# A change to a kernel

A Trainium2 kernel in raw Bass. Each change is traced through the code before it is run; then its result is given, and at the end why.

## The inputs

From the reference program:

~~~python
D_MODEL = 1024
BATCH = 1
SEQ = 1024
DEPTH = 1
DEC_BATCH = 8
DEC_SEQ = 1
PAST_LEN = 8192
PAGE_SIZE = 128
CHUNK = 128
A_WIDTH = D_MODEL
A_HEADS = 8
A_HEAD_DIM = A_WIDTH // A_HEADS
B_WIDTH = D_MODEL
B_GROUPS = 8
CONV_W = 3
FFN_HIDDEN = ((8 * D_MODEL // 3 + 255) // 256) * 256
EPS = 1e-6
IN_COLS = 2 * A_WIDTH + 3 * B_WIDTH + 2 * D_MODEL
SPLITS = (A_WIDTH, 2 * A_WIDTH, 2 * A_WIDTH + B_WIDTH, 2 * A_WIDTH + 2 * B_WIDTH,
          2 * A_WIDTH + 3 * B_WIDTH, 2 * A_WIDTH + 3 * B_WIDTH + D_MODEL)
kernel_name = "hybrid_sgu_shortconv_decoder_step"
_drawn_inputs = setup_inputs
def setup_inputs(seed: int = 0) -> dict:
    key = jax.random.key(seed)
    ks = jax.random.split(key, 24)
    f32 = jnp.float32
    nrm = lambda k, shape, s: (jax.random.normal(k, shape, f32) * s)
    gain = lambda k, shape: (1.0 + 0.05 * jax.random.normal(k, shape, f32))
    return {
        "x_prompt": nrm(ks[0], (BATCH, SEQ, D_MODEL), 1.0),
        "x_sample": nrm(ks[1], (DEC_BATCH, DEC_SEQ, D_MODEL), 1.0),
        "state_conv": nrm(ks[2], (DEPTH, DEC_BATCH, CONV_W - 1, B_WIDTH), 0.5),
        "mix_pre_g": gain(ks[3], (DEPTH, D_MODEL)),
        "mix_post_g": gain(ks[4], (DEPTH, D_MODEL)),
        "w_in": nrm(ks[5], (DEPTH, D_MODEL, IN_COLS), D_MODEL ** -0.5),
        "sgu_ln_g": gain(ks[6], (DEPTH, A_WIDTH)),
        "sgu_ln_b": nrm(ks[7], (DEPTH, A_WIDTH), 0.02),
        "w_s": nrm(ks[8], (DEPTH, A_HEADS, CHUNK, CHUNK), CHUNK ** -0.5),
        "b_s": 1.0 + nrm(ks[9], (DEPTH, A_HEADS, CHUNK), 0.1),
        "conv_w": nrm(ks[10], (DEPTH, CONV_W, B_WIDTH), CONV_W ** -0.5),
        "w_a_out": nrm(ks[11], (DEPTH, A_WIDTH, D_MODEL), A_WIDTH ** -0.5),
        "w_b_out": nrm(ks[12], (DEPTH, B_WIDTH, D_MODEL), B_WIDTH ** -0.5),
        "w_o": nrm(ks[13], (DEPTH, D_MODEL, D_MODEL), D_MODEL ** -0.5),
        "ffn_pre_g": gain(ks[14], (DEPTH, D_MODEL)),
        "ffn_post_g": gain(ks[15], (DEPTH, D_MODEL)),
        "w_gate": nrm(ks[16], (DEPTH, D_MODEL, FFN_HIDDEN), D_MODEL ** -0.5),
        "w_up": nrm(ks[17], (DEPTH, D_MODEL, FFN_HIDDEN), D_MODEL ** -0.5),
        "w_down": nrm(ks[18], (DEPTH, FFN_HIDDEN, D_MODEL), FFN_HIDDEN ** -0.5),
    }
def setup_inputs(seed=0):
    import zlib
    import numpy as np
    out = dict(_drawn_inputs(seed))
    spreads = {}
    factors = {'sgu_ln_b': 2.875}
    for name, (base, spread) in spreads.items():
        noise = np.random.default_rng([zlib.crc32(name.encode()), seed]).standard_normal(out[name].shape)
        drawn = base * np.exp(spread * noise) if base else spread * noise
        out[name] = __import__('jax').numpy.asarray(drawn.astype(out[name].dtype))
    for name, factor in factors.items():
        out[name] = (out[name] * factor).astype(out[name].dtype)
    return out
~~~

## The kernel

This version passes the check below. Parts that the changes do not touch are left out, as marked.

~~~python
from contextlib import ExitStack
import numpy as np
import concourse.bass as bass
from concourse import mybir
D = 1024
SEQ = 1024
NS = 8
KT = D // 128
FFN = 2816
EPS = 1e-6
CS = 258
CP = 260
# ... lines 13 to 19 left out
SLOT_A = [7, 5, 6, 0, 4, 1, 2, 3]
# ... lines 21 to 43 left out
for r, (b, _) in enumerate(RUNS):
# ... lines 45 to 61 left out
def used(b, pos):
# ... lines 63 to 65 left out
    return done(run, max(i for i, n in enumerate(QORDER[b]) if n // 2 == pos // 2))
# ... lines 67 to 76 left out
    return used(b - 1, places(b - 1).index(place))
def lo_at(b, pos):
    return HI_AT[b] + 1 + (pos if b in QORDER else LO_ORDER.index(pos))
def kps(b):
    n = max(b - B_D, 0) // MP
    return K_FIRST[n + 1] - K_FIRST[n] if b >= B_D else MP
def ht_set(j):
    return (1, 0)[j] if j < 2 else j
def slots_of(b):
    return SLOTS_A if b < B_B else SLOTS_B
def quarter_slot(b, q):
    return SLOT_A[q] if b < B_B else q + 4
T_HI = (5, 4, 6, 0, 7, 1, 2, 3)
V_TILES = [8, 0, 1, 2, 3, 4, 5, 6, 7]
HT_ORDER = (0, 2, 1, 3)
# ... lines 92 to 97 stand in the diff
P_OUT, P_CONV, P_LN = 0, KT, 4 * KT
P_ROWS = 5 * KT
def build(nc, x_prompt, x_sample, state_conv, mix_pre_g, mix_post_g, w_in, sgu_ln_g, sgu_ln_b, w_s,
          b_s, conv_w, w_a_out, w_b_out, w_o, ffn_pre_g, ffn_post_g, w_gate, w_up, w_down,
          y_prompt, y_sample, conv_prompt, conv_sample, v_sample):
    f32, f32r, i32 = mybir.dt.float32, mybir.dt.float32r, mybir.dt.int32
    ALU, ACT = mybir.AluOpType, mybir.ActivationFunctionType
    MUL, ADD, SUB = ALU.mult, ALU.add, ALU.subtract
    AX = mybir.AxisListType.X
    x1_dram = nc.dram_tensor("x1_dram", [9, 128, D], f32, kind="Internal").ap()
    ob_dram = nc.dram_tensor("ob_dram", [4, 128, 2, MP, CS], f32, kind="Internal").ap()
    ra_dram = nc.dram_tensor("ra_dram", [MP, 128, 4, 2, CS], f32, kind="Internal").ap()
    rb_dram = nc.dram_tensor("rb_dram", [MP, 128, 4, 2, CS], f32, kind="Internal").ap()
    hid_dram = nc.dram_tensor("hid_dram", [4, 3, 128, 2, MP, CS], f32, kind="Internal").ap()
    ht_dram = nc.dram_tensor("ht_dram", [4, 3, 128, 2, MP, CS], f32, kind="Internal").ap()
    ctx = ExitStack()
    with ctx:
        def sem(name):
            return ctx.enter_context(nc.semaphore(name))
        place = [(nc.sbuf_base + 31) // 32 * 32]
        def at(name, offset, shape, dt=f32):
            return nc.alloc_sbuf_tensor_at(name, shape, dt, offset=offset)
# ... lines 120 to 128 left out
        sa_at = take(2080)
# ... lines 130 to 149 left out
        post_gain, on_rows = q[:, :, 0, 0:256], q[:, :, 1, 0:256]
        pre2_gain = at("pre2_gain", ring_at + 6 * 2048, [128, 8, 512])[:, 0::7]
        x1n_rows = at("x1n_rows", sb_at, [128, D])
        s_a = at("s_a", sa_at, [128, 2, CS])
        s_bc = at("s_bc", sb_at, [128, 2, 2, CS])
        s_b, s_c = s_bc[:, 0], s_bc[:, 1]
        x_rows = [at(f"x_rows{n}", ring_at + 4096 * n, [128, D]) for n in range(2)]
        x_norm = [at(f"x_norm{n}", ring_at + 4096 * (2 + n), [128, D]) for n in range(2)]
        pre_gain = at("pre_gain", ring_at + 4096 * 4, [128, D])
        ws_rows = at("ws_rows", ring_at + 4096 * 5, [128, D])
        hist_rows = at("hist_rows", ring_at + 4096 * 6, [128, D])
        ln_g = at("ln_g", stage_at[1], [128, D])
        ln_b = at("ln_b", stage_at[1] + 4096, [128, D])
        v_smp = at("v_smp", q_at, [128, D])
        ws_t = at("ws_t", q_at + 4 * CS * 4, [128, D])
# ... lines 165 to 170 stand in the diff
        ident = at("ident", take(512), [128, 128])
        ones = at("ones", take(512), [128, 128])
        par = at("par", take(P_ROWS * 4), [128, P_ROWS])
        hist_at = take(512)
        hist = at("hist", hist_at, [128, KT, 2, NS])
        f_smp = at("f_smp", hist_at, [128, KT, NS])
        sum_smp = at("sum_smp", hist_at + 256, [128, NS])
        tail_at = take(320)
        tail = at("tail", tail_at, [128, 2 + NS, KT])
        small = at("small", take(192), [128, 48])
        assert place[0] <= nc.sbuf_usable_end, (place[0], nc.sbuf_usable_end)
        eps, warm = small[:, 46:47], small[:, 47:48]
        ps = ctx.enter_context(nc.psum_tensor("ps", [128, 8, 512], f32))
        def reg(r, gs):
            return ps[:, 2 * r + gs.start:2 * r + gs.stop, 0:CS]
        def slot(s, part, gs=both, kp=slice(0, MP)):
            return tp[:, s, part, gs, kp, 0:CS]
        def slot_f(s, part, gs=both, kp=slice(0, MP)):
            return tp_f[s][:, part, gs, kp, 0:CS]
        def slot_v(s, part, gs=both, kp=slice(0, MP)):
            return slot(s, part, gs, kp).bitcast(f32)
        def bank_pair(b, n=128):
            return ps[:, b:b + 2, :].rearrange("p a (k c) -> p (a k) c", c=128)[:, :, 0:n]
        def quarter(n, k_odd, m_odd):
            return stage[n][:, k_odd::2, 128 * m_odd:128 * m_odd + 128]
        def piece(s, part, gg):
            return tp_f[s][:, part, gg].rearrange("p k c -> p (k c)")[:, 0:D]
        def ring(t, b, pos, kp=MP):
            return t[:, places(b)[pos], 0:128 * kp].rearrange("p (k c) -> p k c", c=128)
        def home(t):
            tb = t // 2
            return tb % 2, tb // 2, 128 * (t % 2)
# ... lines 203 to 207 left out
        y_rows = [piece(5, u // 2, u % 2) for u in range(4)] + [t[:, :] for t in x1_late] \
            + [piece(6, part, 0) for part in range(2)] + [piece(7, 0, 0)]
# ... lines 210 to 230 left out
        w_o_hi, w_o_lo, w_o_raw = [None] * KT, [None] * KT, [None] * KT
        stage_r = at("stage_r", stage_at[0], [128, 2, D], f32r)
        stage_f = at("stage_f", stage_at[0], [128, 2, D])
        w_o_hi[0], w_o_lo[0], w_o_raw[0] = stage_r[:, 0, :], stage_r[:, 1, :], stage_f[:, 1, :]
        for m, p in O_RING.items():
            w_o_hi[m], w_o_lo[m], w_o_raw[m] = (t[:, p:p + 2, :].rearrange("p a c -> p (a c)") for t in (ring_hi, ring_lo, ring_f))
        for m, s in O_SLOT.items():
            w_o_hi[m], w_o_lo[m], w_o_raw[m] = (t.rearrange("p k c -> p (k c)")[:, 0:D]
                                                for t in (tp[:, s, 0, 1], tp[:, s, 1, 1], tp_f[s][:, 1, 1]))
        def w_ring(b, pos, kp=MP):
            if b != B_F:
                hi, lo = ring_hi[:, places(b)[pos]], ring_lo[:, places(b)[pos]]
            else:
                hi, lo = (tp[:, 2 + pos // 2, part, 0].rearrange("p k c -> p (k c)")[:, 512 * (pos % 2):512 * (pos % 2) + 512]
                          for part in range(2))
# ... lines 246 to 300 left out
        h_hi, h_lo = sem("h_hi"), sem("h_lo")
        o_in = [sem(f"o_in{m}") for m in range(KT)]
        o_hi, o_lo = sem("o_hi"), sem("o_lo")
        o_full, o_sq, o_scaled, o_packed = sem("o_full"), sem("o_sq"), sem("o_scaled"), sem("o_packed")
# ... lines 305 to 316 left out
        def rows_of(t):
            return 128 if t < 8 else NS
        @block.tensor
        def _(pe):
            def three(outs, w_h, w_l, x_h, x_l, first, last):
                ins = None
                for n, (w, x) in enumerate(((w_h, x_h), (w_h, x_l), (w_l, x_h))):
                    for o, xc in zip(outs, x):
                        ins = pe.matmul(o, w, xc, start=first and n == 0, stop=last and n == 2)
                return ins
            def turn_norm(i):
                rows = rows_of(V_TILES[i])
# ... lines 329 to 331 left out
                for k in range(KT):
                    at_k = k ^ 1 if i else k
                    ins = pe.transpose(ps[:, xn_bank(i) + k // 4, 128 * (at_k % 4):128 * (at_k % 4) + rows],
                                       x_norm[i % 2][0:rows, 128 * k:128 * k + 128], ident[0:rows, 0:rows])
                ins.then_inc(norm_turned, 1)
            def v_tile(i):
# ... lines 338 to 341 left out
                for k in range(KT):
# ... lines 343 to 346 left out
                    if t == 8:
                        x_h, x_l = smp_hi[:, k, :], smp_lo[:, k, :]
                    else:
                        b, gg, off = home(t)
                        x_h, x_l = (tp[:, SLOT_A[2 * (k % 2) + b], part, gg, k // 2, off:off + 128] for part in range(2))
                    outs = [ps[0:rows_of(t), 2 * (i % 2) + n, :] for n in range(2)]
                    w_h, w_l = ([w[:, k, 512 * n:512 * n + 512] for n in range(2)] for w in (wv_hi_t, wv_lo_t))
                    ins = three(outs, x_h, x_l, w_h, w_l, k == 0, k == KT - 1)
                ins.then_inc(v_full, 1)
            def turn_consts():
# ... lines 357 to 360 left out
                pe.transpose(ps[:, 4, 0:P_ROWS], par_rows[:, :], ident[0:P_ROWS, 0:P_ROWS])
                for k in range(KT):
                    pe.transpose(ps[:, 4, 128 + 16 * k:144 + 16 * k], hist_rows[0:2 * NS, 128 * k:128 * k + 128],
                                 ident[0:2 * NS, 0:2 * NS])
                for k in range(KT):
                    pe.transpose(ps[:, 5, NS * k:NS * k + NS], v_smp[0:NS, 128 * k:128 * k + 128], ident[0:NS, 0:NS])
                for h in range(KT):
                    ins = pe.transpose(ps[:, 6 + h // 4, 128 * (h % 4):128 * (h % 4) + 128],
                                       ws_rows[:, 128 * h:128 * h + 128], ident[:, :])
                ins.then_inc(const_turned, 1)
            def turn_bias():
                pe.wait_ge(const_copied, 3)
                pe.wait_ge(ln_in, 32)
                for h in range(KT):
                    ins = pe.matmul(ps[:, 4 + h // 4, 128 * (h % 4):128 * (h % 4) + 128], ln_b[:, 128 * h:128 * h + 128],
                                    ws_t[:, 128 * h:128 * h + 128], start=True, stop=True)
                ins.then_inc(bias_turned, 1)
            def turn_ident(times):
                for _ in range(times):
                    pe.transpose(ps[:, 0, 0:128], ident[:, :], ident[:, :])
# ... lines 381 to 389 left out
            def mix(m, r):
                for n in range(8):
                    ins = pe.matmul(ps[:, 2 * r + n // 4, 128 * (n % 4):128 * (n % 4) + 128],
                                    gv[:, n, 128 * m:128 * m + 128], ws_t[:, 128 * m:128 * m + 128], start=True, stop=True)
                ins.then_inc(mixed, 1)
            def half(r, i, pair, ready=None):
                b, gs = RUNS[r]
                n = QORDER[b][i]
                outs = [ps[:, 2 * pair + c, 0:CS] for c in range(gs.start, gs.stop)]
                for a in range(2):
                    pos = 2 * (n // 2) + a
                    pe.wait_ge(w_lo, lo_at(b, pos))
                    if ready:
                        pe.wait_ge(*ready(2 * a + n % 2))
                    w_h, w_l = w_ring(b, pos)
                    s = quarter_slot(b, 2 * a + n % 2)
                    for kp in range(kps(b)):
                        ins = three(outs, w_h[:, kp], w_l[:, kp],
                                    *([tp[:, s, part, c, kp, 0:CS] for c in range(gs.start, gs.stop)] for part in range(2)),
# ... lines 409 to 419 left out
            def product(r, p):
# ... lines 421 to 424 left out
                elif p == 5:
                    pe.wait_ge(c11_done, SIDX[r])
                elif p == 6:
                    pe.wait_ge(u1_done, SIDX[r])
                elif RUNS[r - 1][0] != b:
                    bank_free(r - 1, PBANK[p])
                pair, s = PBANK[p], slots_of(b)[p]
                outs = [ps[:, 2 * pair + c, 0:CS] for c in range(gs.start, gs.stop)]
                w_h, w_l = w_ring(b, p)
                for kp in range(kps(b)):
                    ins = three(outs, w_h[:, kp], w_l[:, kp],
                                *([tp[:, s, part, n, kp, 0:CS] for n in range(gs.start, gs.stop)] for part in range(2)),
# ... lines 437 to 477 left out
            for r in range(B_C, B_A):
                for p in range(7):
# ... lines 480 to 482 left out
                    if r == B_RA + 1 and p == 5:
                        pe.wait_ge(tail_ready, KT)
                        pe.wait_ge(c22_done, SIDX[r])
                        pe.transpose(ps[0:(2 + NS) * KT, 2 * W, 0:128], tail[:, :, :].rearrange("p j m -> p (j m)"), ident[:, :]) \
                            .then_inc(tail_turned, 1)
            for i in range(4):
                bank_free(B_A - 1, PLAIN_BANK[i])
                half(B_A, i, PLAIN_BANK[i], lambda q: (a_lo, (2, 1, 3, 4)[q]))
            for r in range(B_A + 1, B_B):
                for p in range(7):
                    if r == B_A + 1 and p in (1, 3, 4, 6):
                        pe.wait_ge(tx_lo, (1, 3, 4, 6).index(p) + 5)
                    product(r, p)
            for r in range(B_B, B_F):
                for i in range(4):
                    bank_free(r - 1, PLAIN_BANK[i])
                    half(r, i, PLAIN_BANK[i], (lambda q: (b_lo, (3, 1, 4, 2)[q])) if r == B_B else None)
            def o_part(i, j, k):
                t, (a, kp) = O_TILES[i], (k % 2, k // 2)
                if i < 2:
# ... lines 503 to 516 stand in the diff
                rows = rows_of(O_TILES[i])
                pe.wait_ge(x1n_ready, i + 1)
                if i:
                    pe.wait_ge(x1n_kept, i)
                for k in range(KT):
                    ins = pe.transpose(ps[:, x1n_banks(i)[k // 4], 128 * (k % 4):128 * (k % 4) + rows],
                                       x1n_rows[0:rows, 128 * k:128 * k + 128], ident[0:rows, 0:rows])
                ins.then_inc(x1n_turned, 1)
            pe.wait_ge(h_lo, 12)
            for j, k in enumerate(O_LOADS):
                for i, pair in ((0, Z), (1, Y)):
                    if j == 0:
                        bank_free(B_F - 1, pair)
                    o_part(i, j, k)
            for i in range(2, 9):
# ... lines 532 to 546 stand in the diff
                if i == 0:
                    pe.wait_ge(o_scaled, 7)
                elif i == 1:
                    pe.wait_ge(x1n_kept, 8)
                else:
                    pe.wait_ge(o_scaled, 6 + i)
                half(r, i, PLAIN_BANK[i], lambda q: (f_lo, (3, 1, 4, 2)[q]))
            turn_x1n(8)
            for i in range(4):
                bank_free(r, PLAIN_BANK[i])
                half(r + 1, i, PLAIN_BANK[i])
            pe.wait_ge(x1n_kept, 9)
            for i in range(4):
                half(r + 2, i, PLAIN_BANK[i], lambda q: (f_lo, (7, 5, 8, 6)[q]))
            for i in range(4):
# ... lines 562 to 577 left out
            def y_total(gg):
                pe.wait_ge(y_added, (14, 18)[gg])
                for n in range(4 + gg):
                    b, _, cols = y_tile(4 * gg + min(n, 3))
                    ins = pe.matmul(ps[:, 6 + gg, n:n + 1], ysum(b)[:, gg, cols], ones[:, 0:1], start=True, stop=True)
                if gg:
                    pe.wait_ge(y_packed, 1)
                    ins = pe.matmul(ps[0:NS, 7, 4:5], sum_smp[:, :], ones[:, 0:1], start=True, stop=True)
                ins.then_inc(y_sum, 1)
            def turn_y(v, u):
# ... lines 588 to 598 left out
                for k in range(4):
                    ins = pe.transpose(ps[0:rows, y_bank(v), 128 * k:128 * k + 128], f_of(4 * half + k), ident[:, :])
# ... lines 601 to 609 left out
            for n, u in enumerate(Y_ORDER):
# ... lines 611 to 617 left out
        def _(sp):
            def x_load(i):
# ... lines 620 to 623 left out
                sp.dma_start(x_rows[i % 2][0:rows_of(t), :], src).then_inc(x_in[i % 2], 16)
# ... lines 625 to 628 left out
            def load(b):
                if b < B_C:
                    src = columns(w_in[0], COL_U + 256 * b)
                elif b < B_RA:
                    src = columns(w_in[0], (COL_C, COL_X, COL_B)[(b - B_C) % 3] + 256 * ((b - B_C) // 3))
                elif b < B_A:
                    src = columns(w_in[0], (COL_RA, COL_RB)[(b - B_RA) // MP] + 256 * (b % MP))
                elif b < B_F:
                    src = columns((w_a_out, w_b_out)[(b - B_A) // MP][0], 256 * (b % MP))
                elif b < B_D:
# ... lines 639 to 641 left out
                if b in RAW_SLOT:
                    sp.wait_ge(o_full, 5 if RAW_HALF[b] == 0 else 7)
# ... lines 644 to 646 left out
                if b == B_F + 2:
                    sp.wait_ge(o_full, 9)
                elif b == B_F + 3:
                    sp.wait_ge(x1n_ready, 9)
                    sp.wait_ge(x1_saved, 16 * 9)
                elif b >= 2:
# ... lines 653 to 691 left out
            for b in range(B_C + 1, B_RA):
                mp, kind = (b - B_C) // 3, (b - B_C) % 3
                if kind == 2:
                    for i, n in enumerate(SPILL):
# ... lines 696 to 701 left out
            def gate_load(b, parts=None):
                for i, n in enumerate(parts or (SPILL if B_A + 1 < b <= B_B else QORDER[b - 1])):
                    if b == B_A:
                        sp.wait_ge(q_saved[n], 16 * 3 * MP)
                    elif b - 1 in QORDER:
# ... lines 707 to 710 left out
            for b in range(B_RA, B_A):
                spill = (ra_dram, rb_dram)[(b - B_RA) // MP]
                for i, n in enumerate(SPILL):
# ... lines 714 to 720 left out
            for b in range(B_A, B_F):
# ... lines 722 to 726 left out
                if b == B_B - 1:
                    for i, n in enumerate((3, 0, 2)):
# ... lines 729 to 732 left out
            def o_load(m):
                if m == 0:
                    sp.wait_ge(w_lo, HI_AT[B_F - 1])
                elif m != 2:
                    sp.wait_ge(prod_done, done(B_F - 1, {1: 1, 3: 1, 4: 2, 5: 3, 6: 3, 7: 3}[m]))
                sp.dma_start(w_o_raw[m], w_o[0][128 * m:128 * m + 128, :]).then_inc(o_in[m], 16)
            def res_load(i):
                t = O_TILES[i]
# ... lines 741 to 746 left out
                sp.dma_start(res[i % 2][0:rows_of(t), :], src).then_inc(res_in[i % 2], 16)
            def x1_save(i):
                t = O_TILES[i]
                rows = rows_of(t)
# ... lines 751 to 769 left out
            for i, n in enumerate(QORDER[B_UP0]):
# ... lines 771 to 777 left out
            def spill_totals(j):
                k = max(k for k in range(3) if K_FIRST[k] <= j)
                for i, t in enumerate(HT_ORDER):
# ... lines 781 to 831 left out
            def x1_load(u):
                if u == SAMPLES:
                    dst, src = y_rows[u][0:NS, :], x1_dram[8, 0:NS, :]
                else:
                    b, gg, cols = y_tile(u)
                    dst, src = y_rows[u], x1_dram[2 * (2 * gg + b) + cols.start // 128]
                sp.dma_start(dst, src).then_inc(x1_in[u // 4], 16)
            def y_store(n, u, columns):
# ... lines 840 to 842 left out
                if u == SAMPLES:
                    dst, rows = y_sample[:, 0, columns], NS
                else:
                    b, gg, cols = y_tile(u)
                    first = 256 * (2 * gg + b) + cols.start
                    dst, rows = y_prompt[0, first:first + 128, columns], 128
                sp.dma_start(dst, y_rows[u][0:rows, columns]).then_inc(y_out, 16)
# ... lines 850 to 861 left out
            for n, u in enumerate(Y_ORDER[:-1]):
# ... lines 863 to 870 left out
        def _(pool):
# ... lines 872 to 877 left out
            for part, (smp, ready) in enumerate(((smp_hi, xn_hi_done), (smp_lo, xn_lo_done))):
                pool.wait_ge(ready, 1)
                for a in range(2):
                    for b in range(2):
                        src = smp[:, a::2, :].rearrange("p k (g b i) -> p g k b i", g=2, b=2)[:, :, :, b, :]
                        pool.tensor_copy(tp[:, SLOT_A[2 * a + b], part, :, :, 256:CS], src).then_inc(smp_spread, 1)
# ... lines 884 to 887 left out
            def rest(b, p):
                kp = kps(b)
                hi, lo = w_ring(b, p, kp)
                pool.wait_ge(w_hi, HI_AT[b] + p + 1)
                if b in QORDER or p in (0, 2, 6):
                    src = raw_part(b, p, kp)
                else:
                    src = ring(ring_f, b, p, kp)
                    pool.wait_ge(s_sum, SUM_BASE[b] + {1: 2, 3: 4, 4: 3, 5: 4}[p])
                pool.tensor_tensor(lo, src, hi.bitcast(f32), SUB).then_inc(w_lo, 1)
            def prepare(b):
                for p in range(4) if b in QORDER else LO_ORDER:
                    rest(b, p)
            for b in range(B_F):
                prepare(b)
# ... lines 903 to 913 stand in the diff
            def sum_square(e):
                if e not in FIRST_SQUARES:
                    m, b, gs = y_event(e)
                    n = squares_before(e)
                    pool.wait_ge(y_sq, e + 1)
                    if n:
                        pool.wait_ge(y_added, n)
                    total = ysum(b)[:, gs]
                    pool.tensor_tensor(total, total, ysq(n % 2)[:, gs], ADD).then_inc(y_added, 1)
            for b in range(B_F + 2, B_END):
                if b > B_D + 2 * MP:
                    e = 4 * (b - 1 - B_D - 2 * MP)
                    rest(b, 0)
                    rest(b, 2)
                    rest(b, 1)
# ... lines 929 to 945 left out
            for v in range(0, 18, 3):
# ... lines 947 to 951 left out
                pool.tensor_tensor(y, y, y_tmp[v // 3 % 2][0:rows, :], ADD).then_inc(y_pool, 1)
# ... lines 953 to 962 left out
        def xn_prompt(t, part):
            b, gg, off = home(t)
            return tp[:, 0:6:5, part, gg, :, off:off + 128] if b else tp[:, 6:8, part, gg, :, off:off + 128]
# ... lines 966 to 973 left out
        def _(act):
            act.wait_ge(consts, 3)
            act.activation(warm, eps, ACT.Gelu_apprx_tanh)
            def square(i):
                rows = rows_of(V_TILES[i])
# ... lines 979 to 986 left out
            def norm_split(i):
                act.wait_ge(norm_turned, i + 1)
                if i == 0:
                    act.activation(smp_hi[:, :, :], bank_pair(xn_bank(0), NS), ACT.Copy).then_inc(xn_hi_done, 1)
                else:
                    act.activation(xn_prompt(V_TILES[i], 0), turned(xn_bank(i)), ACT.Copy).then_inc(xn_hi_done, 1)
            def hi(b, p):
# ... lines 994 to 997 left out
                elif b in QORDER or p in (0, 2, 6):
# ... lines 999 to 1003 left out
                if b == B_UP0:
                    act.wait_ge(o_full, 9)
                    if p == 3:
                        act.wait_ge(x1n_ready, 9)
                elif b and b != B_F:
# ... lines 1009 to 1031 left out
            for i in range(9):
# ... lines 1033 to 1039 left out
                rows = rows_of(V_TILES[i])
                dst = gv[:, V_TILES[i], :] if i else v_smp[0:NS, :]
                act.activation(dst.rearrange("p (a n) -> p a n", a=2), ps[0:rows, 2 * (i % 2):2 * (i % 2) + 2, :],
# ... lines 1043 to 1055 left out
            def u_gelu(n, ready, r):
                act.wait_ge(ready, SIDX[r])
# ... lines 1058 to 1099 left out
            def gate(n, ready, r):
                act.wait_ge(ready, SIDX[r])
# ... lines 1102 to 1107 left out
            for r in range(B_RA, B_A):
# ... lines 1109 to 1128 left out
                if r == B_RA + 1:
                    act.wait_ge(tail_turned, 1)
                    act.wait_ge(b_ready, 4 * MP)
                    act.activation(tail_out[:, :], ps[0:(2 + NS) * KT, 2 * W, 0:128], ACT.Copy).then_inc(tail_copied, 1)
# ... lines 1133 to 1165 left out
            def h_split(mp, i):
# ... lines 1167 to 1169 left out
                act.activation(slot(n, 0, both, mp), g[:, 2 * mp + n // 2, n % 2], ACT.Copy).then_inc(h_hi, 1)
            def o_split(m):
                act.wait_ge(o_in[m], 16)
                act.activation(w_o_hi[m], w_o_raw[m], ACT.Copy).then_inc(o_hi, 1)
# ... lines 1174 to 1180 left out
                    prepare(b + 1, 2)
                    h_split(mp, 3)
                else:
                    o_split(0)
                    o_split(2)
                    for i in range(4):
                        h_split(mp, i)
                        if i:
                            o_split((1, 3, 4)[i - 1])
                    for m in (5, 6, 7):
                        o_split(m)
            def squares_home(i):
                t = O_TILES[i] if O_TILES[i] < 8 else O_TILES[8]
                b, gg, off = home(t)
                return g[0:rows_of(O_TILES[i]), :, b, gg, off:off + 128]
# ... lines 1196 to 1201 stand in the diff
                rows = rows_of(O_TILES[i])
                act.wait_ge(x1_done, i + 1)
                src = res[i % 2][0:rows, :].rearrange("p (k c) -> p k c", c=128)
                act.activation(squares_home(i), src, ACT.Square, accum_out=small[0:rows, 9 + i:10 + i]).then_inc(x1_sq, 1)
            def x1n_keep(i):
                t = O_TILES[i]
                act.wait_ge(x1n_turned, i + 1)
                first, second = x1n_banks(i)
                if t == 8:
                    rows = bank_pair(first, NS).rearrange("p k (g b i) -> p b g k i", g=2, b=2)
                    for b in range(2):
                        for gg in range(2):
                            ins = act.activation(g[:, :, b, gg, 256:CS], rows[:, b, gg], ACT.Copy)
                else:
                    b, gg, off = home(t)
                    dst = g[:, :, b, gg, off:off + 128]
                    if second == first + 1:
                        ins = act.activation(dst, bank_pair(first), ACT.Copy)
                    else:
                        for n, bank in enumerate((first, second)):
                            ins = act.activation(dst[:, 4 * n:4 * n + 4], ps[:, bank, :].rearrange("p (k c) -> p k c", c=128), ACT.Copy)
                ins.then_inc(x1n_kept, 1)
            def f_split(c):
                b, gg = O_CHUNKS[c]
                act.wait_ge(x1n_kept, (3, 5, 7, 9)[c])
                if gg:
                    act.wait_ge(o_full, 9)
                for a in range(2):
                    act.activation(tp[:, 4 + 2 * a + b, 0, gg, :, 0:CS], x1n_part(a, b, gg), ACT.Copy).then_inc(f_hi, 1)
            def silu_plain(r, i):
                n, gs = QORDER[B_F][i], RUNS[r][1]
                act.wait_ge(prod_done, done(r, i))
                act.activation(q[:, n, gs], reg(PLAIN_BANK[i], gs), ACT.Silu).then_inc(pl_act, 1)
            def ft_split(n):
                act.wait_ge(ft_sum, n + 1)
                act.activation(slot(n, 0), slot_f(n, 1), ACT.Copy).then_inc(ft_hi, 1)
            act.activation(warm, eps, ACT.Silu)
            act.wait_ge(h_lo, 16)
# ... lines 1240 to 1257 stand in the diff
            o_square(6)
            f_split(1)
            prepare(B_F)
            x1_square(6)
            x1n_keep(5)
            o_square(7)
            x1_square(7)
            x1n_keep(6)
            r = FIRST_RUN[B_F]
            o_square(8)
            x1n_keep(7)
            prepare(B_UP0, 0, 3)
            f_split(2)
            x1_square(8)
# ... lines 1272 to 1277 left out
            x1n_keep(8)
# ... lines 1279 to 1289 left out
            def silu(n, ready, r):
                act.wait_ge(ready, SIDX[r])
# ... lines 1292 to 1326 left out
            def sq_gain(e):
# ... lines 1328 to 1334 left out
                if e in FIRST_SQUARES:
                    dst = ysum(b)
                else:
                    dst = ysq(n % 2)
                    if n >= 2:
                        act.wait_ge(y_added, n - 1)
                act.activation(dst[:, gs], g[:, m, b, gs], ACT.Square).then_inc(y_sq, 1)
# ... lines 1342 to 1348 left out
            for b in range(B_D, B_END - 1):
                r, (kb, mp) = FIRST_RUN[b], divmod(b - B_D, MP)
                if mp == 0:
                    for i, s in enumerate((7, 1, 2, 3)):
# ... lines 1353 to 1355 left out
                        elif kb == 2:
# ... lines 1357 to 1359 left out
                        elif i == 2:
                            prepare(b + 1, 3, 5)
                    prepare(b + 1, 5)
                elif kb == 2:
# ... lines 1364 to 1373 left out
                elif mp == MP - 1:
# ... lines 1375 to 1384 left out
            def y_scale(v):
# ... lines 1386 to 1391 left out
                act.activation(y_tmp[v // 3 % 2][0:rows, :], ps[0:rows, y_bank(v), :], ACT.Copy, scale=y_scale_of(u)).then_inc(y_scaled, 1)
# ... lines 1393 to 1408 left out
        def _(dve):
            links = [0]
            def link(ins):
                links[0] += 1
                ins.then_inc(chain, 1)
                dve.wait_ge(chain, links[0])
            def rsqrt(y, a, t):
                link(dve.tensor_scalar(y.bitcast(i32), a.bitcast(i32), -0.5, float(0x5F3759DF), MUL, ADD))
                for _ in range(3):
                    link(dve.tensor_scalar(t, y, y, None, MUL))
                    link(dve.tensor_scalar(t, t, -0.5, a, MUL, MUL))
                    link(dve.tensor_scalar(y, t, 1.5, y, ADD, MUL))
            def scale_rows(i):
                rows = rows_of(V_TILES[i])
                a, y, w = (small[0:rows, 20 + n:21 + n] for n in range(3))
                dve.wait_ge(sumsq, i + 1)
                link(dve.tensor_scalar(a, small[0:rows, i:i + 1], 1.0 / D, EPS, MUL, ADD))
# ... lines 1426 to 1431 left out
            def xn_rest(i):
                dve.wait_ge(xn_hi_done, i + 1)
                if i == 0:
                    dve.tensor_tensor(smp_lo[:, :, :], bank_pair(xn_bank(0), NS), smp_hi[:, :, :].bitcast(f32), SUB).then_inc(xn_lo_done, 1)
# ... lines 1436 to 1438 left out
            def v_layer_norm(i):
                rows = rows_of(V_TILES[i])
# ... lines 1441 to 1443 left out
                link(dve.bn_stats(small[0:rows, 30:36], v[:, 512:1024]))
                link(dve.bn_aggr(small[0:rows, 36:38], small[0:rows, 24:36]))
                a, y, w = (small[0:rows, 40 + n:41 + n] for n in range(3))
                link(dve.tensor_scalar(a, small[0:rows, 37:38], EPS, None, ADD))
# ... lines 1448 to 1459 left out
            for i in range(9):
# ... lines 1461 to 1466 left out
                if i == 0:
                    dve.wait_ge(v_norm, 1)
                    dve.wait_ge(ln_in, 32)
                    link(dve.tensor_tensor(v_smp[0:NS, :], v_smp[0:NS, :], ln_g[0:NS, :], MUL))
                    dve.tensor_tensor(v_smp[0:NS, :], v_smp[0:NS, :], ln_b[0:NS, :], ADD).then_inc(vs_ready, 1)
                if i == 7:
                    dve.wait_ge(const_turned, 1)
                    dve.tensor_copy(par[:, :], ps[:, 4, 0:P_ROWS])
                    dve.tensor_copy(hist[:, :, :, :].rearrange("p k t b -> p (k t b)"), ps[:, 4, 128:256]).then_inc(const_copied, 1)
                    dve.wait_ge(mix_in, 32)
                    link(dve.tensor_tensor(mix_s[:, :, :], ps[:, 5, 0:NS * KT].rearrange("p (k b) -> p k b", k=KT),
                                           ws00[:, :].unsqueeze(2).to_broadcast((128, KT, NS)), MUL))
                    dve.tensor_tensor(mix_s[:, :, :], mix_s[:, :, :], mix_b[:, :, 0:1].to_broadcast((128, KT, NS)), ADD).then_inc(const_copied, 1)
            def tx_total(n):
                x_q0, x_q1, x_q2, x_q3, t1, t2, t3, t4 = SLOT_A
                q1, q3 = slot_f(t3, 1), slot_f(t3, 0)
                if n == 0:
                    dve.tensor_tensor(q1, slot_v(x_q1, 0), slot_v(x_q1, 1), ADD)
                    link(dve.tensor_tensor(q3, slot_v(x_q3, 0), slot_v(x_q3, 1), ADD))
                    link(dve.tensor_tensor(slot_f(t1, 1), q1, slot_v(x_q0, 0), SUB))
                    ins = dve.tensor_tensor(slot_f(t1, 1), slot_f(t1, 1), slot_v(x_q0, 1), SUB)
                elif n == 1:
                    dve.wait_ge(tx_sum, 1)
                    ins = dve.tensor_tensor(slot_f(t2, 1), q3, slot_f(t1, 1), SUB)
                elif n == 2:
                    ins = dve.tensor_tensor(slot_f(t3, 1), q3, q1, SUB)
                else:
                    dve.wait_ge(tx_sum, 2)
                    link(dve.tensor_tensor(slot_f(t4, 1), slot_v(x_q2, 0), slot_f(t2, 1), SUB))
                    ins = dve.tensor_tensor(slot_f(t4, 1), slot_f(t4, 1), slot_v(x_q2, 1), ADD)
# ... lines 1497 to 1501 left out
            def sums(b, i):
# ... lines 1503 to 1509 left out
                if i == 0:
                    ins = dve.tensor_tensor(out, a21, a22, ADD)
                elif i == 1:
                    dve.wait_ge(s_sum, SUM_BASE[b] + 1)
                    ins = dve.tensor_tensor(out, ring(ring_f, b, 1, kp), a11, SUB)
                elif i == 2:
                    ins = dve.tensor_tensor(out, a11, a21, SUB)
                else:
                    dve.wait_ge(s_sum, SUM_BASE[b] + 2)
                    ins = dve.tensor_tensor(out, a12, ring(ring_f, b, 3, kp), SUB)
                ins.then_inc(s_sum, 1)
            def c11(r, dst):
# ... lines 1522 to 1524 left out
                dve.tensor_tensor(dst, reg(Y, gs), s_a[:, gs], ADD).then_inc(c11_done, 1)
            def u1(r):
# ... lines 1527 to 1529 left out
                dve.tensor_tensor(s_a[:, gs], reg(X, gs), s_a[:, gs], ADD).then_inc(u1_done, 1)
            def u3(r, dst):
                gs = RUNS[r][1]
                dve.wait_ge(u1_done, SIDX[r])
                dve.tensor_tensor(dst, reg(W, gs), s_a[:, gs], ADD).then_inc(u3_done, 1)
            def u2(r):
# ... lines 1536 to 1538 left out
                dve.tensor_tensor(s_a[:, gs], reg(Z, gs), s_a[:, gs], ADD).then_inc(u2_done, 1)
            def c22(r, dst):
                gs = RUNS[r][1]
                dve.wait_ge(u2_done, SIDX[r])
                dve.tensor_tensor(dst, reg(W, gs), s_a[:, gs], ADD).then_inc(c22_done, 1)
            def c12(r, dst):
# ... lines 1545 to 1547 left out
                dve.tensor_tensor(dst, reg(Y, gs), dst, ADD).then_inc(c12_done, 1)
            def c21(r, dst):
                gs = RUNS[r][1]
                dve.wait_ge(prod_done, done(r, 6))
                dve.tensor_tensor(dst, reg(X, gs), s_a[:, gs], ADD).then_inc(c21_done, 1)
            def mix_evict(m, r):
                heads = gv[:, :, 128 * m:128 * m + 128]
                dve.wait_ge(mixed, m + 1)
                dve.scalar_tensor_tensor(heads, bank_pair(2 * r), par[:, P_LN + m:P_LN + m + 1],
                                         mix_b[:, m:m + 1, :].to_broadcast((128, 8, 128)), MUL, ADD).then_inc(mix_out, 1)
            def u_product(m, b, src):
                smp = mix_s[:, m].rearrange("p (g b i) -> p b g i", g=2, b=2)[:, b]
                dve.wait_ge(mix_out, m + 1)
                dve.tensor_tensor(smp, smp, src[:, :, 256:CS], MUL)
                for gg in range(2):
                    heads = gv[:, 4 * gg + 2 * b:4 * gg + 2 * b + 2, 128 * m:128 * m + 128]
                    ins = dve.tensor_tensor(heads, heads, src[:, gg, 0:256].rearrange("p (h d) -> p h d", h=2), MUL)
# ... lines 1565 to 1573 left out
            dve.tensor_tensor(mix_b[:, :, :], mix_b[:, :, :], bank_pair(4), ADD).then_inc(bias_ready, 1)
# ... lines 1575 to 1628 left out
            def middle(r, nb, dst):
                u1(r)
                u3(r, dst)
# ... lines 1632 to 1645 left out
            def cx_product(m, a, b, x, n):
                smp = tail[:, 2:2 + NS, m].rearrange("p (g b i) -> p b g i", g=2, b=2)[:, b]
                rows = c_in[:, a, 2:2 + SEQ].rearrange("p (g b t) -> p b g t", g=2, b=2)[:, b]
                dve.tensor_tensor(smp, x[:, :, 256:CS], q[:, n, :, 256:CS], MUL)
                return dve.tensor_tensor(rows, x[:, :, 0:256], q[:, n, :, 0:256], MUL)
            def conv(mp, a, taps):
# ... lines 1652 to 1657 left out
                smp = [s.rearrange("p (g b i) -> p g b i", g=2, b=2) for s in (hist[:, m, 0, :], hist[:, m, 1, :], tail[:, 2:2 + NS, m])]
                for k in taps:
                    tap = par[:, P_CONV + KT * k + m:P_CONV + KT * k + m + 1]
                    rows = c_in[:, a, k:k + SEQ].rearrange("p (g b t) -> p g b t", g=2, b=2)
                    if k:
                        dve.wait_ge(conv_step, 3 * m + k)
                        for gg in range(2):
                            dve.scalar_tensor_tensor(out_s[:, gg], smp[k][:, gg], tap, out_s[:, gg], MUL, ADD)
                            ins = dve.scalar_tensor_tensor(out[:, gg], rows[:, gg], tap, out[:, gg], MUL, ADD)
                    else:
                        dve.tensor_scalar(out_s, smp[k], tap, None, MUL)
# ... lines 1669 to 1720 left out
            link(dve.memset(c_in[:, :, 0:2], 0.0))
# ... lines 1722 to 1748 left out
            for n, r in enumerate(range(B_RA, B_A)):
# ... lines 1750 to 1779 left out
            def a_gate(r, n, src, ready):
                mp = r - B_A
                dve.wait_ge(ready, SIDX[r])
# ... lines 1783 to 1804 left out
            for r in range(B_A + 1, B_B):
# ... lines 1806 to 1832 left out
                elif last:
                    b_rest(3)
            dve.wait_ge(a_gated, 4 * (MP - 1))
            def h_rest(step):
                mp, i = divmod(step, 4)
                n = QORDER[B_B][i]
                dve.wait_ge(h_hi, step + 1)
                dve.tensor_tensor(slot(n, 1, both, mp), g[:, 2 * mp + n // 2, n % 2], slot_v(n, 0, both, mp), SUB).then_inc(h_lo, 1)
            for mp, r in enumerate(range(B_B, B_F)):
                for i, n in enumerate(QORDER[r]):
                    step, part, tmp = 4 * mp + i, g[:, 2 * mp + n // 2, n % 2], (s_b, s_c)[i % 2]
# ... lines 1844 to 1849 left out
                    dve.tensor_tensor(part, part, tmp, ADD).then_inc(h_ready, 1)
# ... lines 1851 to 1853 left out
            def o_root(i, col, ready):
                rows = rows_of(O_TILES[i])
                a, y, w = (small[0:rows, 20 + n:21 + n] for n in range(3))
                dve.wait_ge(ready, i + 1)
                link(dve.tensor_scalar(a, small[0:rows, col:col + 1], 1.0 / D, EPS, MUL, ADD))
                rsqrt(y, a, w)
                return y
            def x1(i):
                rows = rows_of(O_TILES[i])
                o_rows = ps[0:rows, O_BANK[i]:O_BANK[i] + 2, :].rearrange("p a (n c) -> p (a n) c", n=2)
# ... lines 1864 to 1869 left out
                dve.wait_ge(res_in[i % 2], 16 * (i // 2 + 1))
                dve.tensor_tensor(sums, sums, on_rows[0:rows], ADD).then_inc(x1_done, 1)
            def x1_norm(i):
                rows = rows_of(O_TILES[i])
                dst, src = (t[0:rows, :].rearrange("p (n c) -> p n c", n=2) for t in (x1n_rows, res[i % 2]))
                y = o_root(i, 9 + i, x1_sq)
                if i == 0:
                    dve.wait_ge(pre2_in, 16)
                else:
                    dve.wait_ge(x1n_turned, i)
                dve.scalar_tensor_tensor(dst, src, y, pre2_gain[0:rows], MUL, MUL).then_inc(x1n_ready, 1)
            def f_rest(c):
                b, gg = O_CHUNKS[c]
                for a in range(2):
                    s = 4 + 2 * a + b
# ... lines 1885 to 1893 stand in the diff
                    f_rest(1)
            def up_plain(r, i):
                n, gs = QORDER[B_UP0][i], RUNS[r][1]
                dve.wait_ge(prod_done, done(r, i))
                dve.wait_ge(pl_act, PL_ACT[r - 1] + i + 1)
                dve.tensor_tensor(q[:, n, gs], reg(PLAIN_BANK[i], gs), q[:, n, gs], MUL).then_inc(pl_dve, 1)
            def ft_total(n):
                dve.wait_ge(x1n_kept, 9)
                if n == 0:
                    ins = dve.tensor_tensor(slot_f(0, 1), x1n_both(0, 1), x1n_both(0, 0), SUB)
                elif n == 1:
                    dve.wait_ge(ft_sum, 1)
                    ins = dve.tensor_tensor(slot_f(1, 1), x1n_both(1, 1), slot_f(0, 1), SUB)
                elif n == 2:
                    dve.wait_ge(prod_done, done(LAST_RUN[B_F], 3))
                    ins = dve.tensor_tensor(slot_f(2, 1), x1n_both(1, 1), x1n_both(0, 1), SUB)
                else:
                    dve.wait_ge(ft_sum, 2)
                    ins = dve.tensor_tensor(slot_f(3, 1), x1n_both(1, 0), slot_f(1, 1), SUB)
# ... lines 1913 to 1951 left out
            for j in range(1, J):
# ... lines 1953 to 1971 left out
                def hidden(n, i, ready):
                    dve.wait_ge(silu_ready, 4 * (j - 1) + 1 + i)
                    dve.wait_ge(ready, SIDX[r + 1])
# ... lines 1975 to 2010 left out
            def down_add(r, i):
# ... lines 2012 to 2015 left out
                part = g[:, n // 2, n % 2]
                dve.wait_ge(prod_done, done(r, i))
                dve.tensor_tensor(part, part, reg(PLAIN_BANK[i], both), ADD).then_inc(pl_dve, 1)
# ... lines 2019 to 2033 left out
            def gather(m, b, src, gs, ready):
                dve.tensor_tensor(g[:, m, b, gs], g[:, m, b, gs], src[:, gs], ADD).then_inc(ready, 1)
            def down_rest(r, ready, count, n=None):
# ... lines 2037 to 2042 left out
                if count:
                    dve.wait_ge(ready, count)
                c11(r, s_b[:, gs])
                dve.wait_ge(c11_done, SIDX[r])
                gather(m, 0, s_b, gs, ready)
# ... lines 2048 to 2053 left out
                dve.wait_ge(ready, count + 1)
# ... lines 2055 to 2059 left out
                gather(m + 1, 1, s_b, gs, ready)
# ... lines 2061 to 2065 left out
                gather(m, 1, s_c, gs, ready)
                dve.wait_ge(ready, count + 2)
                c21(r, s_b[:, gs])
                dve.wait_ge(c21_done, SIDX[r])
                gather(m + 1, 0, s_b, gs, ready)
            def y_root_of(n):
                base, sq, inv_y, tmp = y_small(n)
                total = ps[:, 6 + n, 0:4 + n]
                dve.wait_ge(y_sum, n + 1)
                dve.tensor_scalar(base, total, 1.0 / D, EPS, MUL, ADD).then_inc(y_base, 1)
                dve.wait_ge(y_root, n + 1)
                link(dve.reciprocal(inv_y, sq))
                link(dve.tensor_tensor(tmp, inv_y, inv_y, MUL))
                link(dve.scalar_tensor_tensor(tmp, tmp, -0.5, base, MUL, MUL))
                dve.scalar_tensor_tensor(inv_y, tmp, 1.5, inv_y, ADD, MUL).then_inc(y_rooted, 1)
                dve.wait_ge(y_rooted, n + 1)
            def y_unit(v):
# ... lines 2083 to 2087 left out
                dve.scalar_tensor_tensor(y, ps[0:rows, y_bank(v), :], y_scale_of(u), y, MUL, ADD).then_inc(y_done, 1)
# ... lines 2089 to 2143 left out
~~~

## The check

Each version is built for the chip and then run in the instruction-level simulator with its race detector on. The run must end, and the outputs must be finite and agree with the reference within bounds. A version can fail by a data race, a semaphore race, a deadlock, NaN or inf, wrong values, a read of memory that it has not written, or a refusal by the build. The simulator fills memory that was never written with NaN and refuses most reads of bytes that still belong to an earlier tile.

## Change 1, to the kernel above

~~~diff
--- before.py
+++ after.py
@@ -92,6 +92,7 @@
 O_CHUNKS = [(1, 0), (0, 0), (1, 1), (0, 1)]
 O_LOADS = [0, 2, 1, 3, 4, 5, 6, 7]
 O_TILES = [2, 3, 8, 0, 1, 6, 7, 4, 5]
+O_TURNS = {(3, 2): 0, (4, 1): 1, (5, 1): 2, (5, 6): 3, (6, 5): 4, (7, 5): 5, (8, 5): 6}
 O_BANK = [4, 2, 0] * 3
 O_SLOT = {1: 5, 3: 7, 5: 4, 7: 6}
 O_RING = {2: 4, 4: 0, 6: 2}
@@ -165,6 +166,7 @@
         mix_b = at("mix_b", sb_at, [128, KT, 128])
         smp_hi = at("smp_hi", sa_at, [128, KT, NS], f32r)
         smp_lo = at("smp_lo", sa_at + 256, [128, KT, NS], f32r)
+        smp_o = at("smp_o", sa_at, [128, KT, 32 + NS], f32r)
         par_rows = at("par_rows", sa_at + 512, [P_ROWS, 128])
         ws00 = at("ws00", sa_at + 1024, [128, KT])
         tail_out = s_bc[0:(2 + NS) * KT, 1].rearrange("p a c -> p (a c)")[:, 0:128]
@@ -503,14 +505,18 @@
                     pe.wait_ge(o_lo, j + 1)
                     if kp == MP - 1:
                         pe.wait_ge(h_lo, 13 + a)
+                w_h, w_l = ([w[:, 512 * n:512 * n + 512] for n in range(2)] for w in (w_o_hi[k], w_o_lo[k]))
                 if t == 8:
-                    x_h, x_l = smp_hi[:, k, :], smp_lo[:, k, :]
+                    for part in (1, 0) if j else (0, 1):
+                        rows, w = ((32 + NS, w_h), (NS, w_l))[part]
+                        for n in range(2):
+                            ins = pe.matmul(ps[0:rows, O_BANK[i] + n, :], smp_o[:, k, 0:rows], w[n],
+                                            start=j == 0 and part == 0, stop=j == KT - 1 and part == 0)
                 else:
                     b, gg, off = home(t)
                     x_h, x_l = (tp[:, 2 * a + b, part, gg, kp, off:off + 128] for part in range(2))
-                outs = [ps[0:rows_of(t), O_BANK[i] + n, :] for n in range(2)]
-                w_h, w_l = ([w[:, 512 * n:512 * n + 512] for n in range(2)] for w in (w_o_hi[k], w_o_lo[k]))
-                ins = three(outs, x_h, x_l, w_h, w_l, j == 0, j == KT - 1)
+                    outs = [ps[:, O_BANK[i] + n, :] for n in range(2)]
+                    ins = three(outs, x_h, x_l, w_h, w_l, j == 0, j == KT - 1)
                 if j == KT - 1:
                     ins.then_inc(o_full, 1)
             def turn_x1n(i):
@@ -532,15 +538,15 @@
                 if i == 2:
                     bank_free(B_F - 1, X)
                     bank_free(B_F - 1, W)
-                    pe.wait_ge(o_packed, 8)
+                    pe.wait_ge(o_packed, 9)
                 elif i == 3:
                     pe.wait_ge(h_lo, 16)
                 if i >= 3:
                     pe.wait_ge(o_scaled, i - 2)
                 for j, k in enumerate(O_LOADS):
                     o_part(i, j, k)
-                    if j == (KT - 1 if i == 2 else KT - 3):
-                        turn_x1n(i - 2)
+                    if (i, j) in O_TURNS:
+                        turn_x1n(O_TURNS[i, j])
             turn_x1n(7)
             r = FIRST_RUN[B_F]
             for i in range(4):
@@ -903,11 +909,13 @@
             for i, m in enumerate(O_LOADS):
                 pool.wait_ge(o_hi, i + 1)
                 pool.tensor_tensor(w_o_lo[m], w_o_raw[m], w_o_hi[m].bitcast(f32), SUB).then_inc(o_lo, 1)
-            for part, (smp, ready) in enumerate(((smp_hi, h_hi), (smp_lo, h_lo))):
+            pool.wait_ge(h_hi, 16)
+            pool.memset(smp_o[:, :, NS:32].bitcast(f32), 0.0).then_inc(o_packed, 1)
+            for part, ready in enumerate((h_hi, h_lo)):
                 pool.wait_ge(ready, 16)
                 for a in range(2):
                     for b in range(2):
-                        dst = smp[:, a::2, :].rearrange("p k (g b i) -> p g k b i", g=2, b=2)[:, :, :, b, :]
+                        dst = smp_o[:, a::2, 32 * part:32 * part + NS].rearrange("p k (g b i) -> p g k b i", g=2, b=2)[:, :, :, b, :]
                         pool.tensor_copy(dst, tp[:, 2 * a + b, part, :, :, 256:CS]).then_inc(o_packed, 1)
             prepare(B_F)
             prepare(B_UP0)
@@ -1196,6 +1204,8 @@
             def o_square(i):
                 rows = rows_of(O_TILES[i])
                 act.wait_ge(o_full, i + 1)
+                if rows == NS:
+                    act.wait_ge(o_packed, 10)
                 src = ps[0:rows, O_BANK[i]:O_BANK[i] + 2, :].rearrange("p a (k c) -> p (a k) c", c=128)
                 act.activation(squares_home(i), src, ACT.Square, accum_out=small[0:rows, i:i + 1]).then_inc(o_sq, 1)
             def x1_square(i):
@@ -1240,18 +1250,18 @@
             o_square(0)
             o_square(1)
             x1_square(0)
-            o_square(2)
             x1n_keep(0)
             x1_square(1)
+            o_square(2)
+            o_square(3)
             x1n_keep(1)
-            o_square(3)
             x1_square(2)
+            o_square(4)
+            x1_square(3)
             x1n_keep(2)
-            x1_square(3)
-            o_square(4)
             f_split(0)
+            x1n_keep(3)
             x1_square(4)
-            x1n_keep(3)
             o_square(5)
             x1_square(5)
             x1n_keep(4)
@@ -1885,9 +1895,18 @@
                     dve.wait_ge(f_hi, 2 * c + a + 1)
                     dve.tensor_tensor(tp[:, s, 1, gg, :, 0:CS], x1n_part(a, b, gg), tp[:, s, 0, gg, :, 0:CS].bitcast(f32), SUB) \
                         .then_inc(f_lo, 1)
+            def o_fold(i):
+                b, gg, off = home(O_TILES[7])
+                low = g[0:NS, :, b, gg, off:off + 128]
+                whole, part = (ps[p:p + NS, O_BANK[i]:O_BANK[i] + 2, :].rearrange("p a (k c) -> p (a k) c", c=128) for p in (0, 32))
+                dve.wait_ge(o_full, i + 1)
+                link(dve.tensor_copy(low, part))
+                dve.tensor_tensor(whole, whole, low, ADD).then_inc(o_packed, 1)
             for i in range(9):
                 x1(i)
-                if i == 5:
+                if i == 1:
+                    o_fold(2)
+                elif i == 5:
                     f_rest(0)
                 x1_norm(i)
                 if i == 7:
~~~

### Trace

1. The hunks, in the diff's order:
- `O_TURNS`: a table from (tile step i, load step j) to the x1n turn issued there.
- `smp_o`: [128, 8, 40] f32r at `sa_at`, over `smp_hi`, `smp_lo`, `par_rows`, `ws00` and `s_a`.
- `o_part`: the sample tile (i = 2, banks 0 and 1) uses a 40-row and an 8-row matmul per half.
- PE loop: the wait becomes `o_packed` 9, and turns go by `O_TURNS`.
- Pool: waits `h_hi` 16, a memset of columns 8..31 increments `o_packed`, and copies go to columns 0..7 and 32..39.
- `o_square`: waits `o_packed` 10 for the sample tile.
- ACT: reorders squares and keeps.
- DVE: `o_fold(2)` after `x1(1)`, using ps rows 32..39, ps rows 0..7 and a piece of `g`.

2. Table. Turns 0..6 sit at (3,2), (4,1), (5,1), (5,6), (6,5), (7,5), (8,5). Each key has i in 2..8 and j in 0..7, so each is met once and in order. Turns 7 and 8 remain explicit, giving nine in total.

3. `smp_o` bytes: 8·40·4 = 1280, inside `take(2080)`, so no space is added. Does the larger footprint hit live data in bytes 512..1279? `par_rows` and `ws00` belong to the constants, long past. `s_a` covers all 2064 bytes and is used by DVE in the product runs before B_B. The printed h code uses `s_b, s_c` as tmp, not `s_a`. Pool's first write follows `pool.wait_ge(h_hi, 16)`, and h_split follows DVE's `h_ready` work, issued after those runs. The old copy into bytes 0..255 rested on the same wait; the wider write is also ordered by it. Tensors in the unseen lines 120 to 148 cannot be judged.

4. Who writes what PE reads? Columns 0..7 are the part 0 copies, `32 * part : 32 * part + NS`, and columns 32..39 the part 1 copies. The memset fills 8..31. All 40 are written. The k coverage is a = 0, 1 through `a::2`, and the two b values cover the eight samples with g and i. Destination strides are element steps within a partition, with partitions from dim 0. Pool touches only SBUF.

5. Count of `o_packed`: memset 1, then 4 and 4 copies, so 9. PE waits for 9 at i = 2. Could the DVE increment supply one of those nine? DVE's comes after `dve.wait_ge(o_full, 3)`, and PE gives the third `o_full` only after passing the wait for 9. So 9 means all of Pool's, and 10 means the fold too. Pool cores running apart do no harm: the nine instructions write disjoint columns and PE waits on all completions.

6. Matmuls by hand. At j = 0 the order is (0, 1). Part 0: rows = 40, weight `w_h`, start=True on banks 0 and 1; rows 0..7 get hi·w_h, rows 8..31 zeros, rows 32..39 lo·w_h. Part 1: rows = 8, weight `w_l`, start=False, adds hi·w_l to rows 0..7. At j = 1..7 the order is (1, 0), with no start. At j = 7 the last pair is part 0 with stop=True, so `ins` is the 40-row matmul on bank 1 and carries `o_full`.

7. Do the written-bits agree? The Trainium skill's PSUM page says a starting matmul clears the bank over the quadrants it writes, and that bits are set per quadrant and column. The starting 40-row write covers quadrants 0 and 1 in each bank, and every later write stays in them. No second start occurs in the group. The 8-row matmuls find quadrant 0's bits set and add. Inactive rows 40..63 are never read. The output starts at partition 0, each output is 512 fp32, one bank.

8. Operand types: f32r on both sides, as before. `smp_o[:, :, NS:32].bitcast(f32)` memset with 0.0 is a plain SBUF write. Whether the builder objects to a zero written as f32 and read as f32r, the Trainium skill does not say; zero has the same bits either way. This stays a small doubt, not a finding.

9. `o_fold`. `O_TILES[7]` is 4; home(4) has tb = 2, so b 0, gg 1, off 0. `low` is g[0:8, :, 0, 1, 0:128], shape [8, 8, 128]; `part` and `whole` rearrange [8, 2, 512] to the same shape. The copy starts at PSUM partition 32 and writes from partition 0, both quadrant starts. The add has one PSUM input and one SBUF input, which respects the one-PSUM-input rule, and writes 4-byte fp32. The `link` waits for the copy before `low` is read.

10. Is that piece of `g` free? The h data there is read by h_split and h_rest; the fold follows `o_full` 3, thus `o_packed` 9, thus `h_hi` 16 and `h_lo` 16. The sample squares go to home(5), off 128, disjoint. The next writer is `o_square(7)`, far behind `o_full` 8, which needs `o_scaled` 5, later on DVE.

11. Banks 0 and 1. PE at i = 3 writes banks 4 and 5, at i = 4 banks 2 and 3. It returns to 0 and 1 at i = 5 after `o_scaled` 3, from `x1(2)`, which runs after the fold. ACT reads bank 0 in `o_square(2)` only after `o_packed` 10. No bank collision. `x1n_banks` is left out; `bank_free(B_F - 1, W)` remains ahead of the first turn.

12. Deadlock, first trips. PE reaches `o_full` 3 with no turn in the way. ACT: squares 0 and 1, `x1_square(0)`. DVE: `x1(0)`, `x1_norm(0)`, ready 1, `x1(1)`, fold with `o_full` 3. PE i = 3: `o_scaled` 1, turn 0 with ready 1. ACT: keep 0, `x1_square(1)` with x1_done 2, `o_square(2)` with 10, `o_square(3)` with `o_full` 4. DVE: `x1_norm(1)` has x1_sq 2 and turned 1. It closes.

13. Middle. PE i = 4: `o_scaled` 2, turn 1 with ready 2 and kept 1. ACT: keep 1, `x1_square(2)` after `x1(2)` with o_sq 3; `o_square(4)` with `o_full` 5; `x1_square(3)` after `x1(3)` with o_sq 4. PE i = 5: `o_scaled` 3, turn 2 with ready 3 and kept 2. ACT: keep 2, `f_split(0)` with kept 3. PE at j = 6: turn 3 with ready 4 and kept 3. ACT: keep 3, `x1_square(4)` with o_sq 5 already given, `o_square(5)` with `o_full` 6, `x1_square(5)`. None waits behind itself.

14. Last. i = 6, 7, 8 need ready 5, 6, 7 and kept 4, 5, 6. ACT's keeps 4, 5 and 6 follow `x1_square` 5, 6 and 7, whose DVE halves need turned 5, 6, 7 at most one step later. Turn 7 needs ready 8, given by `x1_norm(7)` with turned 7. SP's printed waits on `o_full` 5, 7 and 9 now need no later turn than before: the tile before 5 carried turn 2 and now carries turn 1.

15. Does the ACT reorder break data? `f_split(0)` takes chunk (1, 0): tiles 2, 3 and the samples, keeps 0..2, all ahead of it. Its destination is gg 0 of slots 5 and 7, while the w_o weights occupy gg 1. `x1n_keep(3)` now follows it and writes tile 0's home (0, 0), outside that chunk. `squares_home` 3 is overwritten only by keep 3, after `x1_square(3)`.

16. Weighing: no fault is found in order, counts, bits or values; the sum is still the three products. The riskiest new access is the fold's read of PSUM rows 32..39, closed by `dve.wait_ge(o_full, i + 1)` and, for the readers after it, `act.wait_ge(o_packed, 10)`. What doubt remains lies in the left-out lines and the f32 memset under f32r. The forecast is a pass.

Verdict before the run: it passes the check (chance of passing: 85 in 100).

### Result

The version passed the check. It also gave the right result on a Trainium2 chip.

## Why change 1 passed

A near version read memory that it had not written, or went out of bounds:

~~~text
RuntimeError: Attempt to read data for sbuf tensor smp_o_93 (id: 50) accessed memory that's potentially conflicting with
  - smp_zero_94 (line 120, 
~~~

From that version to this one:

~~~diff
--- before.py
+++ after.py
@@ -167,5 +167,5 @@
         smp_hi = at("smp_hi", sa_at, [128, KT, NS], f32r)
         smp_lo = at("smp_lo", sa_at + 256, [128, KT, NS], f32r)
-        smp_o, smp_zero = (at(name, sa_at, [128, KT, 32 + NS], dt) for name, dt in (("smp_o", f32r), ("smp_zero", f32)))
+        smp_o = at("smp_o", sa_at, [128, KT, 32 + NS], f32r)
         par_rows = at("par_rows", sa_at + 512, [P_ROWS, 128])
         ws00 = at("ws00", sa_at + 1024, [128, KT])
@@ -508,8 +508,9 @@
                 w_h, w_l = ([w[:, 512 * n:512 * n + 512] for n in range(2)] for w in (w_o_hi[k], w_o_lo[k]))
                 if t == 8:
-                    for n in range(2):
-                        pe.matmul(ps[0:32 + NS, O_BANK[i] + n, :], smp_o[:, k, :], w_h[n], start=j == 0, stop=j == KT - 1)
-                    for n in range(2):
-                        ins = pe.matmul(ps[0:NS, O_BANK[i] + n, :], smp_o[:, k, 0:NS], w_l[n], start=False, stop=j == KT - 1)
+                    for part in (1, 0) if j else (0, 1):
+                        rows, w = ((32 + NS, w_h), (NS, w_l))[part]
+                        for n in range(2):
+                            ins = pe.matmul(ps[0:rows, O_BANK[i] + n, :], smp_o[:, k, 0:rows], w[n],
+                                            start=j == 0 and part == 0, stop=j == KT - 1 and part == 0)
                 else:
                     b, gg, off = home(t)
@@ -910,5 +911,5 @@
                 pool.tensor_tensor(w_o_lo[m], w_o_raw[m], w_o_hi[m].bitcast(f32), SUB).then_inc(o_lo, 1)
             pool.wait_ge(h_hi, 16)
-            pool.memset(smp_zero[:, :, NS:32], 0.0).then_inc(o_packed, 1)
+            pool.memset(smp_o[:, :, NS:32].bitcast(f32), 0.0).then_inc(o_packed, 1)
             for part, ready in enumerate((h_hi, h_lo)):
                 pool.wait_ge(ready, 16)
~~~

The easiest break lay in who owns the zeros. PE reads all of `smp_o[:, k, 0:rows]`, 40 columns in part 0, so columns 8 to 31 must be written under that name. This version does so with `pool.memset(smp_o[:, :, NS:32].bitcast(f32), 0.0)`; the two sets of copies fill columns 0 to 7 and 32 to 39 of the same tensor, and `pe.wait_ge(o_packed, 9)` waits for 1 + 4 + 4.

The near version declared `smp_zero` as a second f32 tensor at `sa_at` and wrote the zeros through it. Its message reports a read of `smp_o` meeting memory potentially conflicting with `smp_zero`. The memset and the 40-row read are the pair that fits; that is likely, as the reader is not named. The deciding rule comes from the message and the checker's stated refusal of most reads of bytes that still belong to an earlier tile: in the simulator, overlapping storage last written under one tensor's name may, for most reads, not be read under another's. A bitcast changes the type and keeps the tensor.

The bytes would be the same zeros under either name, but no chip run of the near version is shown. The middle hunk reorders the parts and moves `stop`; the message does not concern it.

The trace in hindsight. The forecast was right. Step 4 decided the operand, counting 8 + 24 + 8 columns, and step 5 the 9 and 10 of `o_packed`. Step 4 never says in words that the memset must go through `smp_o` itself, the point on which the near version failed, and step 16 names the fold's PSUM read as the riskiest access instead. Step 3 left open the tensors of lines 120 to 148, and step 11 the unseen `x1n_banks`; both rested on left-out lines. The pass settles these for the simulator and step 8's doubt about an f32 zero under f32r for the build; the chip result shows right output as well.

To carry over. When a change pads an operand with zeros where tensors are placed by hand over one another, check that the fill is written through the tensor that the matmul reads, with a bitcast for the type rather than a second tensor at the same offset.
